# A change to a kernel

A Trainium2 kernel in Tile for eight cores. Each change is traced through the code before it is run; then its result is given, and at the end why.

## The inputs

From the reference program:

~~~python
D_MODEL = 1024
BATCH = 1
SEQ = 1024
DEPTH = 1
CHUNK = 64
MIX_WIDTH = D_MODEL
POOL_WIDTH = D_MODEL // 2
POOL_GROUPS = 4
POOL_GROUP_DIM = POOL_WIDTH // POOL_GROUPS
POOL_WINDOWS = (2, 4, 8, 16)
GDN_WIDTH = MIX_WIDTH - POOL_WIDTH
GDN_HEADS = 4
GDN_HEAD_DIM = GDN_WIDTH // GDN_HEADS
CONV_WIDTH = 4
D_FF = 4 * D_MODEL
EPS = 1e-6
IN_WIDTH = POOL_WIDTH + 4 * GDN_WIDTH + 2 * GDN_HEADS
kernel_name = "hybrid_pool_gdn_trunk"
_drawn_inputs = setup_float32
def setup_float32(seed: int = 0) -> dict:
    key = jax.random.key(0)
    ks = jax.random.split(key, 16)
    nrm = jax.random.normal
    H, Dh = GDN_HEADS, GDN_HEAD_DIM
    x = nrm(ks[0], (BATCH, SEQ, D_MODEL), jnp.float32)
    norm_mix = 1.0 + 0.02 * nrm(ks[1], (DEPTH, D_MODEL), jnp.float32)
    w_in = nrm(ks[2], (DEPTH, D_MODEL, IN_WIDTH), jnp.float32) * D_MODEL ** -0.5
    conv_w = nrm(ks[3], (DEPTH, CONV_WIDTH, 3 * GDN_WIDTH), jnp.float32) * CONV_WIDTH ** -0.5
    w_pool = nrm(ks[4], (DEPTH, POOL_GROUPS, POOL_GROUP_DIM, POOL_GROUP_DIM), jnp.float32) * POOL_GROUP_DIM ** -0.5
    pool_scale = 1.0 + 0.1 * nrm(ks[5], (DEPTH, POOL_WIDTH), jnp.float32)
    a_log = jnp.log(jax.random.uniform(ks[6], (DEPTH, H), jnp.float32, 1.0, 16.0))
    dt = jnp.exp(jax.random.uniform(ks[7], (DEPTH, H), jnp.float32, math.log(1e-3), math.log(1e-1)))
    dt_bias = dt + jnp.log(-jnp.expm1(-dt))
    gdn_norm = 1.0 + 0.02 * nrm(ks[8], (DEPTH, Dh), jnp.float32)
    w_out = nrm(ks[9], (DEPTH, MIX_WIDTH, D_MODEL), jnp.float32) * MIX_WIDTH ** -0.5
    norm_mlp = 1.0 + 0.02 * nrm(ks[10], (DEPTH, D_MODEL), jnp.float32)
    w_up = nrm(ks[11], (DEPTH, D_MODEL, D_FF), jnp.float32) * D_MODEL ** -0.5
    w_down = nrm(ks[12], (DEPTH, D_FF, D_MODEL), jnp.float32) * D_FF ** -0.5
    norm_final = 1.0 + 0.02 * nrm(ks[13], (D_MODEL,), jnp.float32)
    return {"x": x, "norm_mix": norm_mix, "w_in": w_in, "conv_w": conv_w, "w_pool": w_pool,
            "pool_scale": pool_scale, "a_log": a_log, "dt_bias": dt_bias, "gdn_norm": gdn_norm,
            "w_out": w_out, "norm_mlp": norm_mlp, "w_up": w_up, "w_down": w_down,
            "norm_final": norm_final}
def setup_float32(seed=0):
    import zlib
    import numpy as np
    out = dict(_drawn_inputs(seed))
    spreads = {}
    factors = {'norm_mix': 3.284,
     'gdn_norm': 20.044,
     'norm_mlp': 11.431,
     'norm_final': 20.313,
     'pool_scale': 2.874}
    for name, (base, spread) in spreads.items():
        noise = np.random.default_rng([zlib.crc32(name.encode()), seed]).standard_normal(out[name].shape)
        drawn = base * np.exp(spread * noise) if base else spread * noise
        out[name] = __import__('jax').numpy.asarray(drawn.astype(out[name].dtype))
    for name, factor in factors.items():
        out[name] = (out[name] * factor).astype(out[name].dtype)
    return out
def setup_inputs():
    return {k: jnp.asarray(v).astype(jnp.bfloat16) for k, v in setup_float32(0).items()}
~~~

## The kernel

This version passes the check below.

~~~python
import numpy as np
import ml_dtypes
import concourse.bass as bass
from concourse import mybir
F = mybir.ActivationFunctionType
A = mybir.AluOpType
BF = mybir.dt.bfloat16
F32 = mybir.dt.float32
G8 = [list(range(8))]
EPS = 1e-6
def input_shard_spec():
    ax = ("core_a", "core_b", "hbm")
    return {"w_up": (None, None, ax), "w_down": (None, ax, None), "norm_final": (ax,)}
def _tables():
    n = np.arange(128)
    part, free = n[:, None], n[None, :]
    ident = (part == free).astype(np.float32)
    neg = np.where(free > part, 0.0, -1e30).astype(np.float32)
    m0t = -((free > part) & (free // 8 == part // 8)).astype(np.float32)
    m0 = -((part > free) & (free // 8 == part // 8)).astype(np.float32)
    m1 = -((part > free) & (free // 32 == part // 32) & (free // 8 != part // 8)).astype(np.float32)
    m2 = -((part > free) & (free // 32 != part // 32)).astype(np.float32)
    table = np.stack([ident, neg, m0t, m0, m1, m2], axis=1).astype(ml_dtypes.bfloat16)
    upper = (part <= free).astype(np.float32)
    core = np.ones((8, 65), np.float32)
    core[0, 0] = 0.0
    for c in range(8):
        for g, w in enumerate((2, 4, 8, 16)):
            core[c, 1 + 16 * g:17 + 16 * g] = 1.0 / np.minimum(c * 128 + np.arange(16) + 1, w)
    return table, upper, core
def kernel(tc, ins, outs):
    nc = tc.nc
    table_np, upper_np, core_np = _tables()
    d_table = nc.inline_tensor(table_np, name="c_table")
    d_upper = nc.inline_tensor(upper_np, name="c_upper")
    d_core = nc.inline_tensor(core_np, name="c_core")
    x = ins["x"][0]
    w_in = ins["w_in"][0].rearrange("(k p) n -> p k n", p=128)
    nc.allow_non_contiguous_dma(reason="small parameter loads").__enter__()
    ET = mybir.EngineType
    pid = nc.sync.partition_id()
    nc.scalar.preload_act_table_set("natural_log_exp_and_others")
    with tc.sbuf_pool(name="sb", bufs=1) as sb, tc.psum_pool(name="ps", bufs=3) as ps:
        with tc.manual_schedule(engines={ET.PE, ET.SP, ET.Activation, ET.DVE}):
            share = {}
            for tag, bufs, names in (
                ("f2", 4, "k_ex v_ex q_ex zex rk ro junkh hT sqh hb"),
                ("b1", 6, "k_cv k_sg v_cv v_sg q_cv q_sg zc zs rkb og rob"),
                ("prj", 2, "k_pr v_pr q_pr"),
                ("wkat", 1, "wk aT"),
                ("dg", 3, "dg4 dg8 dg0"),
                ("u2t", 4, "u2_0 u2_1 u2_2 u2_3"),
            ):
                for nm_ in names.split():
                    share[nm_] = (tag, bufs)
            def T(shape, dt, name, tag=None, bufs=1):
                tag, bufs = share.get(name, (tag or name, bufs))
                return sb.tile(shape, dt, name=name, tag=tag, bufs=bufs)
            def P(tag, dt=F32):
                return ps.tile([128, 512] if dt == F32 else [128, 1024], dt, tag=tag, name="ps_" + tag, bufs=4 if tag == "l" else 2)
            tab = T([128, 6, 128], BF, "tab")
            nc.scalar.dma_start(out=tab[:], in_=d_table[:, :, :])
            ident = tab[:, 0, :]
            rows = T([56, 128], BF, "rows")
            rows2 = T([16, 128], BF, "rows2")
            nc.scalar.dma_start(out=rows[8:56, :], in_=ins["conv_w"][0].rearrange("j (t p) -> (j t) p", p=128))
            nc.scalar.dma_start(out=rows[0:8, :], in_=ins["norm_mix"][0].rearrange("(k p) -> k p", p=128))
            x_sb = T([128, 1024], BF, "x_sb")
            xh = T([16, 1024], BF, "xh")
            core = T([128, 65], F32, "core")
            nc.sync.dma_start(out=x_sb[:], in_=x[bass.ds(pid * 128, 128), :])
            nc.sync.dma_start(out=xh[:], in_=x[bass.ds(((pid + 7) % 8) * 128 + 112, 16), :])
            w_ab = T([128, 8, 8], BF, "w_ab")
            nc.sync.dma_start(out=w_ab[:], in_=w_in[:, :, 2560:2568])
            wk = T([128, 8, 512], BF, "wk")
            nc.sync.dma_start(out=wk[:, :, 0:256], in_=w_in[:, :, 1024:1280])
            nc.sync.dma_start(out=core[:], in_=d_core[bass.ds(pid, 1), :].to_broadcast([128, 65]))
            nc.sync.dma_start(out=wk[:, :, 256:512], in_=w_in[:, :, 1280:1536])
            al = T([128, 4], BF, "al")
            dtb = T([128, 4], BF, "dtb")
            nc.sync.dma_start(out=al[:], in_=ins["a_log"][:, :].to_broadcast([128, 4]))
            nc.sync.dma_start(out=dtb[:], in_=ins["dt_bias"][:, :].to_broadcast([128, 4]))
            upper = T([128, 128], F32, "upper")
            nc.sync.dma_start(out=upper[:], in_=d_upper[:, :])
            nc.sync.dma_start(out=rows2[0:4, :], in_=ins["pool_scale"][0].rearrange("(g p) -> g p", p=128))
            nc.sync.dma_start(out=rows2[4:5, :], in_=ins["gdn_norm"][:, :])
            nc.sync.dma_start(out=rows2[5:13, :], in_=ins["norm_mlp"][0].rearrange("(k p) -> k p", p=128))
            wv = T([128, 8, 512], BF, "wv")
            nc.sync.dma_start(out=wv[:], in_=w_in[:, :, 1536:2048])
            wq = T([128, 8, 512], BF, "wq")
            nc.sync.dma_start(out=wq[:], in_=w_in[:, :, 512:1024])
            wp = T([128, 8, 512], BF, "wp")
            nc.sync.dma_start(out=wp[:], in_=w_in[:, :, 0:512])
            wpool = T([128, 4, 128], BF, "wpool")
            nc.sync.dma_start(out=wpool[:], in_=ins["w_pool"][0].rearrange("g c d -> c g d"))
            wz = T([128, 8, 512], BF, "wz")
            nc.sync.dma_start(out=wz[:], in_=w_in[:, :, 2048:2560])
            wo = T([128, 8, 1024], BF, "wo")
            nc.sync.dma_start(out=wo[:], in_=ins["w_out"][0].rearrange("(k p) n -> p k n", p=128))
            wup = T([128, 8, 512], BF, "wup")
            nc.sync.dma_start(out=wup[:], in_=ins["w_up"][0].rearrange("(k p) n -> p k n", p=128))
            wdn = T([128, 4, 1024], BF, "wdn")
            nc.sync.dma_start(out=wdn[:], in_=ins["w_down"][0].rearrange("(k p) n -> p k n", p=128))
            wfb = T([128, 128], BF, "wfb")
            nc.sync.dma_start(out=wfb[:], in_=ins["norm_final"][:].unsqueeze(0).to_broadcast([128, 128]))
            ones_bf = T([128, 512], BF, "ones_bf")
            nc.gpsimd.memset(ones_bf[:], 1.0)
            ones = ones_bf[:, 0:128]
            epsb = T([128, 1], F32, "epsb")
            nc.gpsimd.memset(epsb[:], EPS)
            ones_f = T([128, 128], F32, "ones_f")
            nc.gpsimd.memset(ones_f[:], 1.0)
            mean_bf = T([128, 128], BF, "mean_bf")
            nc.gpsimd.memset(mean_bf[:], 1.0 / 128)
            epsq = T([128, 1], F32, "epsq")
            nc.gpsimd.memset(epsq[:], EPS * EPS * 128)
            Sall = T([128, 8, 64], BF, "Sall")
            nc.gpsimd.memset(Sall[:, 0, :], 0.0)
            def act(out, in_, func, **kw):
                return nc.scalar.activation(out=out, in_=in_, func=func, **kw)
            def stt(out, in0, scalar, in1, op0, op1, **kw):
                return nc.vector.scalar_tensor_tensor(out=out, in0=in0, scalar=scalar, in1=in1, op0=op0, op1=op1, **kw)
            def tt(out, in0, in1, op, eng=None):
                return (eng or nc.vector).tensor_tensor(out=out, in0=in0, in1=in1, op=op)
            def ts(out, in0, s1, s2, op0, op1=None, eng=None):
                kw = {} if op1 is None else {"op1": op1}
                return (eng or nc.vector).tensor_scalar(out=out, in0=in0, scalar1=s1, scalar2=s2, op0=op0, **kw)
            def cp(out, in_, dve):
                return nc.vector.tensor_copy(out=out, in_=in_) if dve else act(out, in_, F.Copy)
            mm = nc.tensor.matmul
            def tr(out, in_, idn):
                return nc.tensor.transpose(out=out, in_=in_, identity=idn)
            warm = P("l")
            def warm_up(n):
                for i in range(n):
                    mm(warm[:], lhsT=ones, rhs=ones_bf[:], start=True, stop=True)
            warm_up(3)
            par = T([128, 72], F32, "par")
            pp = P("g", BF)
            tr(pp[:, 0:56], rows[0:56, :], tab[0:56, 0, 0:56])
            nc.vector.tensor_copy(out=par[:, 0:56], in_=pp[:, 0:56])
            warm_up(5)
            def build_diag(t0, eng, lo=0, hi=16, d=None):
                d = d or T([128, 16, 128], BF, f"dg{t0}")
                for i in range(lo, hi):
                    j, h = divmod(i, 4)
                    c = 8 + j * 12 + t0 + h
                    ts(d[:, i, :], ident, par[:, c:c + 1], None, A.mult, eng=eng)
                return d
            dgk = build_diag(4, nc.vector, 0, 3)
            def build_diag_pool(t0):
                d = T([128, 16, 128], BF, f"dg{t0}")
                cols = par[:, 8:56].rearrange("p (j t) -> p j t", j=4)[:, :, t0:t0 + 4]
                for j in range(4):
                    tt(d[:, 4 * j:4 * j + 4, :], ident.unsqueeze(1).to_broadcast([128, 4, 128]), cols[:, j, :].unsqueeze(2).to_broadcast([128, 4, 128]), A.mult, eng=nc.gpsimd)
                return d
            dgv = build_diag_pool(8)
            dgq = build_diag_pool(0)
            ss = T([128, 4], F32, "ss")
            junk = T([128, 1024], BF, "junk")
            junkh = T([128, 1024], BF, "junkh")
            act(junk[:, 0:512], x_sb[:, 0:512], F.Square, accum_out=ss[:, 0:1])
            stt(junkh[:, 0:512], x_sb[:, 512:1024], 1.0, x_sb[:, 512:1024], A.mult, A.mult, accum_out=ss[:, 1:2])
            r = T([128, 4], F32, "r")
            tt(r[:, 0:1], ss[:, 0:1], ss[:, 1:2], A.add)
            act(r[:, 1:2], r[:, 0:1], F.Ln, scale=1.0 / 1024, bias=epsb[:])
            act(r[:, 2:3], r[:, 1:2], F.Exp, scale=-0.5)
            act(junk[0:16, 512:1024], xh[:, 0:512], F.Square, accum_out=ss[0:16, 2:3])
            stt(junkh[0:16, 512:1024], xh[:, 512:1024], 1.0, xh[:, 512:1024], A.mult, A.mult, accum_out=ss[0:16, 3:4])
            dr = T([128, 128], BF, "dr")
            ts(dr[:], ident, r[:, 2:3], None, A.mult)
            rh = T([16, 4], F32, "rh")
            tt(rh[:, 0:1], ss[0:16, 2:3], ss[0:16, 3:4], A.add)
            act(rh[:, 1:2], rh[:, 0:1], F.Ln, scale=1.0 / 1024, bias=epsb[0:16, :])
            act(rh[:, 2:3], rh[:, 1:2], F.Exp, scale=-0.5)
            drh = T([16, 16], BF, "drh")
            ts(drh[:], tab[0:16, 0, 0:16], rh[:, 2:3], core[0:16, 0:1], A.mult, A.mult)
            uT = T([128, 8, 144], BF, "uT")
            pA, pB, pH = P("g"), P("g"), P("l")
            for k in range(8):
                mm((pA if k < 4 else pB)[:, (k % 4) * 128:(k % 4) * 128 + 128], lhsT=x_sb[:, k * 128:(k + 1) * 128], rhs=dr[:], start=True, stop=True)
            warm_up(3)
            for k in range(8):
                mm(pH[:, k * 16:k * 16 + 16], lhsT=xh[:, k * 128:(k + 1) * 128], rhs=drh[:], start=True, stop=True)
            v4 = lambda p: p[:].rearrange("p (h t) -> p h t", h=4)
            tt(uT[:, 0:4, 16:144], v4(pA), par[:, 0:4].unsqueeze(2).to_broadcast([128, 4, 128]), A.mult)
            for k in range(4, 8):
                act(uT[:, k, 16:144], pB[:, (k % 4) * 128:(k % 4) * 128 + 128], F.Copy, scale=par[:, k:k + 1])
            tt(uT[:, :, 0:16], pH[:, 0:128].rearrange("p (k t) -> p k t", k=8), par[:, 0:8].unsqueeze(2).to_broadcast([128, 8, 16]), A.mult)
            warm_up(2)
        with tc.manual_schedule(engines={ET.PE, ET.SP}):
            def proj_mm(w, dst, h, lo=0, hi=8, off=0):
                for k in range(lo, hi):
                    mm(dst, lhsT=w[:, k, h * 128:(h + 1) * 128], rhs=uT[:, k, off:144], start=(k == 0), stop=(k == 7))
            def proj_gen(w, pr, dves):
                for hp in range(2):
                    p = P("g")
                    pv = p[:, 0:288].rearrange("p (h t) -> p h t", h=2)
                    for hh in range(2):
                        for q in range(2):
                            proj_mm(w, pv[:, hh, :], hp * 2 + hh, 4 * q, 4 * q + 4)
                            yield
                    cp(pr[:, 2 * hp:2 * hp + 2, :], pv, dves[hp])
            def conv_gen(dg, pr, cv, out, ex, sg, order=(0, 1)):
                for hp in order:
                    pc = P("g")
                    for hh in range(2):
                        h = hp * 2 + hh
                        for j in range(4):
                            mm(pc[:, hh * 128:(hh + 1) * 128], lhsT=dg[:, 4 * j + h, :], rhs=pr[:, h, 13 + j:141 + j], start=(j == 0), stop=(j == 3))
                        yield
                    sl = slice(hp * 256, hp * 256 + 256)
                    ts(cv[:, sl], pc[:, 0:256], -40.0, None, A.max)
                    act(ex[:, sl], cv[:, sl], F.Exp, scale=-1.0)
                    act(ex[:, sl], ex[:, sl], F.Ln, bias=1.0)
                    act(sg[:, sl], ex[:, sl], F.Exp, scale=-1.0)
                    tt(out[:, 2 * hp:2 * hp + 2, :].rearrange("p h t -> p (h t)"), cv[:, sl], sg[:, sl], A.mult)
            def tiles(nm):
                return (T([128, 4, 144], BF, nm + "_pr"), T([128, 512], BF, nm + "_cv"), T([128, 4, 128], BF, nm + "_T"), T([128, 512], F32, nm + "_ex"), T([128, 512], BF, nm + "_sg"))
            def run(gen, n=10 ** 6):
                for _ in range(n):
                    try:
                        next(gen)
                    except StopIteration:
                        return False
                return True
            pab = P("l")
            for k in range(8):
                mm(pab[:, 0:8], lhsT=uT[:, k, 16:144], rhs=w_ab[:, k, :], start=(k == 0), stop=(k == 7))
            expA = T([128, 4], F32, "expA")
            arg = T([128, 8], F32, "arg")
            t_a = T([128, 4], F32, "t_a")
            g = T([128, 4], F32, "g")
            sqb = T([128, 4], F32, "sqb")
            act(expA[:], al[:], F.Exp)
            tt(t_a[:], pab[:, 0:4], dtb[:], A.add)
            ts(arg[:, 4:8], pab[:, 4:8], -1.0, 40.0, A.mult, A.min)
            stt(arg[:, 0:4], t_a[:], -1.0, t_a[:], A.mult, A.min)
            act(arg[:], arg[:], F.Exp)
            act(arg[:], arg[:], F.Ln, bias=1.0)
            act(sqb[:], arg[:, 4:8], F.Exp, scale=-1.0)
            stt(g[:], t_a[:], 0.0, arg[:, 0:4], A.max, A.add)
            stt(g[:], g[:], -1.0, expA[:], A.mult, A.mult)
            ug = T([128, 4, 128], F32, "ug")
            dsb = T([128, 4, 128], BF, "dsb")
            for h in range(4):
                ts(ug[:, h, :], upper[:], g[:, h:h + 1], None, A.mult)
            tt(dsb[:], ident.unsqueeze(1).to_broadcast([128, 4, 128]), sqb[:].unsqueeze(2).to_broadcast([128, 4, 128]), A.mult, eng=nc.gpsimd)
            degl = T([128, 4, 128], BF, "degl")
            k_pr, k_cv, kT, k_ex, k_sg = tiles("k")
            gk = proj_gen(wk, k_pr, (True, False))
            run(gk, 4)
            build_diag(4, nc.vector, 3, 10, dgk)
            run(gk)
            build_diag(4, nc.vector, 10, 16, dgk)
            v_pr, v_cv, vT, v_ex, v_sg = tiles("v")
            gvp = proj_gen(wv, v_pr, (False, False))
            gck = conv_gen(dgk, k_pr, k_cv, kT, k_ex, k_sg)
            run(gck, 2)
            pgc = P("l")
            mm(pgc[:, 0:4], lhsT=upper[:], rhs=g[:], start=True, stop=True)
            gc = T([128, 4], F32, "gc")
            ngc = T([128, 4], F32, "ngc")
            run(gck, 2)
            run(gck)
            pg = P("l")
            pgv = pg[:].rearrange("p (h i) -> p h i", h=4)
            mm(pg[:], lhsT=ones_f[:], rhs=ug[:].rearrange("p h i -> p (h i)"), start=True, stop=True)
            run(gvp, 1)
            run(gvp, 2)
            kh = T([128, 4, 128], BF, "kh")
            sqk = T([128, 512], BF, "sqk")
            rk = T([128, 512], F32, "rk")
            rkb = T([128, 512], BF, "rkb")
            pns = [None, None]
            def k_norm_a(hp):
                sl = slice(hp * 256, hp * 256 + 256)
                kv = kT[:, 2 * hp:2 * hp + 2, :].rearrange("p h t -> p (h t)")
                tt(sqk[:, sl], kv, kv, A.mult)
                pns[hp] = P("l")
                mm(pns[hp][:, 0:256], lhsT=ones, rhs=sqk[:, sl], start=True, stop=True)
            def k_norm_b(hp):
                sl = slice(hp * 256, hp * 256 + 256)
                kv = kT[:, 2 * hp:2 * hp + 2, :].rearrange("p h t -> p (h t)")
                act(rk[:, sl], pns[hp][:, 0:256], F.Ln, bias=epsb[:])
                act(rkb[:, sl], rk[:, sl], F.Exp, scale=-0.5)
                tt(kh[:, 2 * hp:2 * hp + 2, :].rearrange("p h t -> p (h t)"), kv, rkb[:, sl], A.mult)
            EG = T([128, 512], BF, "EG")
            gl = T([128, 4], F32, "gl")
            egl = T([128, 4], F32, "egl")
            kds = T([128, 4], F32, "kds")
            nsbeg = T([128, 4], F32, "nsbeg")
            Dst = T([128, 4, 128], BF, "Dst")
            DT = T([128, 4, 128], BF, "DT")
            nc.vector.tensor_copy(out=gc[:], in_=pgc[:, 0:4])
            ts(ngc[:], pgc[:, 0:4], -1.0, None, A.mult)
            nc.vector.tensor_copy(out=gl[:], in_=pgv[:, :, 127])
            mm(pg[:], lhsT=ident, rhs=tab[:, 1, :].unsqueeze(1).to_broadcast([128, 4, 128]), start=False, stop=True, skip_group_check=True)
            for h in range(4):
                act(Dst[:, h, :], pgv[:, h, :], F.Exp, bias=ngc[:, h:h + 1])
            k_norm_a(0)
            psb = P("l")
            mm(psb[:], lhsT=ones, rhs=dsb[:].rearrange("p h i -> p (h i)"), start=True, stop=True)
            tt(DT[:], psb[:].rearrange("p (h i) -> p h i", h=4), Dst[:], A.mult)
            run(gvp, 2)
            def mask(i):
                return tab[:, 1 + i, :].unsqueeze(1).to_broadcast([128, 4, 128])
            k_norm_a(1)
            D0T = T([128, 4, 128], BF, "D0T")
            tt(D0T[:], DT[:], mask(1), A.mult)
            pdt = P("l", BF)
            for h in range(4):
                tr(pdt[:, h * 128:(h + 1) * 128], DT[:, h, :], ident)
            Dn = T([128, 4, 128], BF, "Dn")
            nc.vector.tensor_copy(out=Dn[:].rearrange("p h i -> p (h i)"), in_=pdt[:, 0:512])
            D0 = T([128, 4, 128], BF, "D0")
            tt(D0[:], Dn[:], mask(2), A.mult)
            D1 = T([128, 4, 128], BF, "D1")
            tt(D1[:], Dn[:], mask(3), A.mult, eng=nc.gpsimd)
            D2 = T([128, 4, 128], BF, "D2")
            tt(D2[:], Dn[:], mask(4), A.mult, eng=nc.gpsimd)
            for hp in range(2):
                k_norm_b(hp)
                run(gvp, 1)
            tt(kds[:], gl[:], gc[:], A.subtract)
            act(egl[:], gl[:], F.Exp)
            act(kds[:], kds[:], F.Exp)
            act(nsbeg[:], gc[:], F.Exp)
            stt(nsbeg[:], nsbeg[:], -1.0, sqb[:], A.mult, A.mult)
            L0T = T([128, 4, 128], BF, "L0T")
            L0 = T([128, 4, 128], BF, "L0")
            L0I = T([128, 4, 128], BF, "L0I")
            KK = T([128, 4, 128], BF, "KK")
            L1 = T([128, 4, 128], BF, "L1")
            L2 = T([128, 4, 128], BF, "L2")
            pks = []
            for hp in range(2):
                pk = P("l")
                pks.append(pk[:, 0:256].rearrange("p (h t) -> p h t", h=2))
                for hh in range(2):
                    mm(pks[hp][:, hh, :], lhsT=kh[:, 2 * hp + hh, :], rhs=kh[:, 2 * hp + hh, :], start=True, stop=True)
            idb2 = ident.unsqueeze(1).to_broadcast([128, 2, 128])
            for hp in range(2):
                hs = slice(2 * hp, 2 * hp + 2)
                cp(KK[:, hs, :], pks[hp], hp == 1)
                tt(L0T[:, hs, :], KK[:, hs, :], D0T[:, hs, :], A.mult)
                tt(L0[:, hs, :], KK[:, hs, :], D0[:, hs, :], A.mult)
            for hp in range(2):
                hs = slice(2 * hp, 2 * hp + 2)
                tt(L0I[:, hs, :], L0[:, hs, :], idb2, A.add)
                tt(L1[:, hs, :], KK[:, hs, :], D1[:, hs, :], A.mult, eng=nc.gpsimd)
            for h in range(4):
                ts(degl[:, h, :], ident, egl[:, h:h + 1], None, A.mult, eng=nc.gpsimd)
            for hp in range(2):
                hs = slice(2 * hp, 2 * hp + 2)
                tt(L2[:, hs, :], KK[:, hs, :], D2[:, hs, :], A.mult, eng=nc.gpsimd)
            Dinc = T([128, 4, 128], BF, "Dinc")
            tt(Dinc[:], Dst[:], ident.unsqueeze(1).to_broadcast([128, 4, 128]), A.add, eng=nc.gpsimd)
            run(gvp)
            rhs = T([128, 4, 256], BF, "rhs")
            kd = T([128, 4, 128], BF, "kd")
            ktok = T([128, 4, 128], BF, "ktok")
            def ktok_gen():
                pkt = P("g", BF)
                for h in range(4):
                    tr(pkt[:, h * 128:(h + 1) * 128], kh[:, h, :], ident)
                yield
                act(ktok[:].rearrange("p h t -> p (h t)"), pkt[:, 0:512], F.Copy)
                tt(rhs[:, :, 128:256], ktok[:], nsbeg[:].unsqueeze(2).to_broadcast([128, 4, 128]), A.mult, eng=nc.gpsimd)
                tt(kd[:], ktok[:], kds[:].unsqueeze(2).to_broadcast([128, 4, 128]), A.mult, eng=nc.gpsimd)
                yield
            def vtok_gen():
                pvt = P("g", BF)
                for h in range(4):
                    tr(pvt[:, h * 128:(h + 1) * 128], vT[:, h, :], ident)
                yield
                for h in range(4):
                    act(rhs[:, h, 0:128], pvt[:, h * 128:(h + 1) * 128], F.Copy, scale=sqb[:, h:h + 1])
                    if h % 2:
                        yield
            q_pr, q_cv, qT, q_ex, q_sg = tiles("q")
            ppr = T([128, 4, 144], F32, "ppr")
            pso = [T([128, 4, 144], F32, f"pso{i}") for i in range(2)]
            inv = T([128, 4, 128], F32, "inv")
            pl = T([128, 4, 128], BF, "pl")
            for gi, w in enumerate((2, 4, 8, 16)):
                nc.gpsimd.memset(inv[:, gi, 16:128], 1.0 / w)
            nc.gpsimd.tensor_copy(out=inv[:, :, 0:16], in_=core[:, 1:65].rearrange("p (g t) -> p g t", g=4))
            def pool_sums():
                prev = ppr
                for i, d in enumerate((1, 2, 4, 8)):
                    nx = pso[i % 2]
                    lo = 2 * d - 1
                    tt(nx[:, i:4, lo:144], prev[:, i:4, lo:144], prev[:, i:4, lo - d:144 - d], A.add, eng=nc.gpsimd)
                    tt(inv[:, i, :], nx[:, i, 16:144], inv[:, i, :], A.mult, eng=nc.gpsimd)
                    prev = nx
                tt(pl[:], inv[:], ppr[:, :, 16:144], A.subtract, eng=nc.gpsimd)
            def fill_gen():
                yield from ktok_gen()
                pg2 = P("g")
                mm(pg2[:], lhsT=ones_f[:], rhs=ug[:].rearrange("p h i -> p (h i)"), start=True, stop=True)
                act(EG[:], pg2[:], F.Exp)
                yield
                yield from conv_gen(dgv, v_pr, v_cv, vT, v_ex, v_sg)
                gp = proj_gen(wp, ppr, (False, False))
                for _ in range(6):
                    next(gp)
                    yield
                yield from vtok_gen()
                yield from gp
                pool_sums()
                yield from proj_gen(wq, q_pr, (False, False))
            fills = fill_gen()
            def link(hp, lv, prods, names, adds):
                pts = [P("l") for _ in prods]
                for n, prod in enumerate(prods):
                    for hh in range(2):
                        o = pts[n][:, hh * 128:hh * 128 + 128]
                        terms = prod(hh)
                        for i, (a, b) in enumerate(terms):
                            mm(o, lhsT=a, rhs=b, start=(i == 0), stop=(i == len(terms) - 1))
                outs_ = []
                for n, nm in enumerate(names):
                    t = T([128, 2, 128], BF, f"{nm}_{lv}_{hp}", tag=f"lk{hp}{n}" if lv < 8 else None, bufs=3 if lv < 8 else 1)
                    src_ = pts[n][:, 0:256].rearrange("p (h i) -> p h i", h=2)
                    if adds[n] is None:
                        cp(t[:], src_, (n == 0) if len(names) == 2 else (hp == 0))
                    else:
                        tt(t[:], src_, adds[n], A.add)
                    outs_.append(t)
                return outs_
            I = ident
            cur, TT_ = [None, None], [None, None]
            c0, c1 = [None, None], [None, None]
            for hp in range(2):
                a = lambda hh, t, hp=hp: t[:, 2 * hp + hh, :]
                c0[hp] = link(hp, 0, [lambda hh: [(a(hh, L0T), a(hh, L0))], lambda hh: [(a(hh, L0), a(hh, L0T))]], ["A2", "A2T"], [None, None])
                run(fills, 1)
            for hp in range(2):
                a = lambda hh, t, hp=hp: t[:, 2 * hp + hh, :]
                b2, b2t = c0[hp]
                c1[hp] = link(hp, 1, [lambda hh: [(b2t[:, hh, :], a(hh, L0I))], lambda hh: [(b2[:, hh, :], b2t[:, hh, :]), (I, I)]], ["X", "A4T"], [L0I[:, 2 * hp:2 * hp + 2, :], None])
                run(fills, 1)
            for hp in range(2):
                X, a4t = c1[hp]
                cur[hp] = link(hp, 2, [lambda hh: [(a4t[:, hh, :], X[:, hh, :])], lambda hh: [(X[:, hh, :], a4t[:, hh, :])]], ["T", "TT"], [None, None])
                run(fills, 1)
            for lv, L in ((3, L1), (6, L2)):
                NN, QX = [None, None], [None, None]
                for hp in range(2):
                    t_, tt_ = cur[hp]
                    NN[hp] = link(hp, lv, [lambda hh: [(tt_[:, hh, :], L[:, 2 * hp + hh, :])], lambda hh: [(L[:, 2 * hp + hh, :], tt_[:, hh, :])]], ["N", "NT"], [None, None])
                    run(fills, 1)
                for hp in range(2):
                    t_, tt_ = cur[hp]
                    n_, nt_ = NN[hp]
                    QX[hp] = link(hp, lv + 1, [lambda hh: [(nt_[:, hh, :], t_[:, hh, :])], lambda hh: [(n_[:, hh, :], nt_[:, hh, :]), (I, I)]], ["X", "Q2"], [t_[:], None])
                    run(fills, 1)
                for hp in range(2):
                    x_, q_ = QX[hp]
                    if lv == 6:
                        (TT_[hp],) = link(hp, 8, [lambda hh: [(x_[:, hh, :], q_[:, hh, :])]], ["TT"], [None])
                    else:
                        cur[hp] = link(hp, lv + 2, [lambda hh: [(q_[:, hh, :], x_[:, hh, :])], lambda hh: [(x_[:, hh, :], q_[:, hh, :])]], ["T", "TT"], [None, None])
                    run(fills, 1)
            VK = T([128, 4, 256], BF, "VK")
            for h in range(4):
                p = P("l")
                mm(p[:, 0:256], lhsT=TT_[h // 2][:, h % 2, :], rhs=rhs[:, h, :], start=True, stop=True)
                cp(VK[:, h, :], p[:, 0:256], h % 2 == 0)
            src = T([128, 8, 192], BF, "src")
            srcv = src[:].rearrange("p (h c) f -> p h c f", c=2)
            for hp in range(2):
                p, pb = P("l"), P("l")
                for hh in range(2):
                    h = 2 * hp + hh
                    mm(p[:, hh * 128:hh * 128 + 128], lhsT=ident, rhs=degl[:, h, :], start=True, stop=False)
                    mm(p[:, hh * 128:hh * 128 + 128], lhsT=VK[:, h, 128:256], rhs=kd[:, h, :], start=False, stop=True)
                for hh in range(2):
                    h = 2 * hp + hh
                    mm(pb[:, hh * 128:hh * 128 + 128], lhsT=kd[:, h, :], rhs=VK[:, h, 0:128], start=True, stop=True)
                hs = slice(2 * hp, 2 * hp + 2)
                nc.vector.tensor_copy(out=srcv[:, hs, 0, 0:128], in_=p[:, 0:256].rearrange("p (h f) -> p h f", h=2))
                act(srcv[:, hs, :, 128:192], pb[:, 0:256].rearrange("p (h c f) -> p h c f", h=2, c=2), F.Copy)
                nc.vector.tensor_copy(out=srcv[:, hs, 1, 0:128], in_=srcv[:, hs, 0, 0:128])
            dst = T([128, 8, 192], BF, "dst")
            with tc.collective(replica_groups=G8, shared_outs=[dst[:]], sems=1) as cc:
                inc = cc.remote_dma_broadcast_einops(dst[:], src[:], remote_sem=cc.sems[0], rearrange="R p S f -> S p R f")
                cc.wait_inc(cc.sems[0], inc, acquire=[dst[:]])
            mixT = T([128, 8, 128], BF, "mixT")
            sqq = T([128, 512], BF, "sqq")
            qd = T([128, 512], BF, "qd")
            aiT = T([128, 4, 128], BF, "aiT")
            QE = T([128, 512], BF, "QE")
            zc, zex = T([128, 512], BF, "zc"), T([128, 512], F32, "zex")
            zs, zg = T([128, 512], BF, "zs"), T([128, 512], BF, "zg")
            ph = [P("h"), P("h")]
            def hblk(c):
                return ph[c // 4][:, (c % 4) * 128:(c % 4) * 128 + 128]
            def proj_z(h):
                proj_mm(wz, pz[:, h * 128:(h + 1) * 128], h, 0, 8, 16)
            run(fills)
            pq = P("l", BF)
            tr(pq[:, 0:13], rows2[0:13, :], tab[0:13, 0, 0:13])
        with tc.manual_schedule(engines={ET.PE, ET.SP, ET.DVE}):
            qTf = qT[:].rearrange("p h t -> p (h t)")
            def step(c):
                p = P("l")
                mm(p[:, 0:64], lhsT=ident, rhs=dst[:, c, 128:192], start=True, stop=False)
                mm(p[:, 0:64], lhsT=dst[:, c, 0:128], rhs=Sall[:, c, :], start=False, stop=True)
                nc.vector.tensor_copy(out=Sall[:, c + 1, :], in_=p[:, 0:64])
            def conv_mm(hp):
                pc = P("g")
                for hh in range(2):
                    h = hp * 2 + hh
                    for j in range(4):
                        mm(pc[:, hh * 128:(hh + 1) * 128], lhsT=dgq[:, 4 * j + h, :], rhs=q_pr[:, h, 13 + j:141 + j], start=(j == 0), stop=(j == 3))
                sl = slice(hp * 256, hp * 256 + 256)
                ts(q_cv[:, sl], pc[:, 0:256], -40.0, None, A.max)
                act(q_ex[:, sl], q_cv[:, sl], F.Exp, scale=-1.0)
                act(q_ex[:, sl], q_ex[:, sl], F.Ln, bias=1.0)
                act(q_sg[:, sl], q_ex[:, sl], F.Exp, scale=-1.0)
            def q_mul(hp):
                sl = slice(hp * 256, hp * 256 + 256)
                tt(qTf[:, sl], q_cv[:, sl], q_sg[:, sl], A.mult)
            def z_exp(hp):
                sl = slice(hp * 256, hp * 256 + 256)
                ts(zc[:, sl], pz[:, sl], -40.0, None, A.max)
                act(zex[:, sl], zc[:, sl], F.Exp, scale=-1.0)
                act(zex[:, sl], zex[:, sl], F.Ln, bias=1.0)
                act(zs[:, sl], zex[:, sl], F.Exp, scale=-1.0)
            nc.vector.tensor_copy(out=par[:, 56:69], in_=pq[:, 0:13])
            nc.vector.tensor_copy(out=Sall[:, 1, :], in_=dst[:, 0, 128:192])
            step(1)
            conv_mm(0)
            step(2)
            conv_mm(1)
            step(3)
            pz = P("g")
            proj_z(0)
            step(4)
            proj_z(1)
            q_mul(0)
            step(5)
            for c in range(4):
                mm(hblk(c), lhsT=x_sb[:, c * 128:(c + 1) * 128], rhs=ident, start=(c % 4 == 0), stop=False, skip_group_check=True)
            q_mul(1)
            step(6)
            Sin = T([128, 8, 64], BF, "Sin")
            with tc.collective(replica_groups=G8, shared_outs=[Sin[:]], sems=1) as cc:
                inc = cc.remote_dma_broadcast_einops(Sin[:], Sall[:], remote_sem=cc.sems[0], rearrange="R p S f -> S p R f")
                cc.wait_inc(cc.sems[0], inc, acquire=[Sin[:]])
            pqk = P("g")
            for h in range(4):
                mm(pqk[:, h * 128:(h + 1) * 128], lhsT=kh[:, h, :], rhs=qT[:, h, :], start=True, stop=True)
            tt(qd[:], qTf, EG[:], A.mult)
            act(sqq[:], qTf, F.Square, scale=float((EPS * 128) ** 0.5))
            tt(aiT[:].rearrange("p h t -> p (h t)"), pqk[:], Dinc[:].rearrange("p h t -> p (h t)"), A.mult)
            proj_z(2)
            proj_z(3)
            pqe = P("l")
            for h in range(4):
                sl = slice(h * 128, h * 128 + 128)
                mm(pqe[:, sl], lhsT=ident, rhs=qd[:, sl], start=True, stop=False)
                mm(pqe[:, sl], lhsT=VK[:, h, 128:256], rhs=aiT[:, h, :], start=False, stop=True)
            z_exp(0)
            z_exp(1)
            nc.vector.tensor_copy(out=QE[:], in_=pqe[:])
            po = [P("l"), P("l")]
            for h in range(4):
                mm(po[h // 2][:, (h % 2) * 128:(h % 2) * 128 + 128], lhsT=VK[:, h, 0:128], rhs=aiT[:, h, :], start=(h % 2 == 0), stop=False, skip_group_check=True)
            for c in range(4, 8):
                mm(hblk(c), lhsT=x_sb[:, c * 128:(c + 1) * 128], rhs=ident, start=(c % 4 == 0), stop=False, skip_group_check=True)
            for hp in range(2):
                for hh in range(2):
                    h = 2 * hp + hh
                    mm(po[hp][:, hh * 128:hh * 128 + 128], lhsT=Sin[:, 2 * h:2 * h + 2, :], rhs=QE[:, h * 128:h * 128 + 128], start=False, stop=True, skip_group_check=True)
            pu = P("g")
            for gi in range(4):
                mm(pu[:, gi * 128:gi * 128 + 128], lhsT=wpool[:, gi, :], rhs=pl[:, gi, :], start=True, stop=True)
            sqo = T([128, 512], BF, "sqo")
            og = T([128, 512], BF, "og")
            ro = T([128, 512], F32, "ro")
            rob = T([128, 512], BF, "rob")
            pno = [None, None]
            for hp in range(2):
                sl = slice(hp * 256, hp * 256 + 256)
                act(sqo[:, sl], po[hp][:, 0:256], F.Square)
            tt(mixT[:, 0:4, :], pu[:].rearrange("p (h t) -> p h t", h=4), par[:, 56:60].unsqueeze(2).to_broadcast([128, 4, 128]), A.mult)
            for hp in range(2):
                sl = slice(hp * 256, hp * 256 + 256)
                stt(zg[:, sl], zc[:, sl], par[:, 60:61], zs[:, sl], A.mult, A.mult)
            def wo_part(ks, last):
                for c in range(8):
                    for k in ks:
                        mm(hblk(c), lhsT=wo[:, k, c * 128:(c + 1) * 128], rhs=mixT[:, k, :], start=False, stop=(last and k == ks[-1]), skip_group_check=True)
            for hp in range(2):
                sl = slice(hp * 256, hp * 256 + 256)
                pno[hp] = P("g")
                mm(pno[hp][:, 0:256], lhsT=ones, rhs=sqq[:, sl], start=True, stop=False)
                mm(pno[hp][:, 0:256], lhsT=mean_bf[:], rhs=sqo[:, sl], start=False, stop=True)
                act(ro[:, sl], pno[hp][:, 0:256], F.Ln, bias=epsq[:])
                act(rob[:, sl], ro[:, sl], F.Exp, scale=-0.5)
                tt(og[:, sl], po[hp][:, 0:256], zg[:, sl], A.mult)
            wo_part((0, 1, 2, 3), False)
            for hp in range(2):
                sl = slice(hp * 256, hp * 256 + 256)
                tt(mixT[:, 4 + 2 * hp:6 + 2 * hp, :].rearrange("p h t -> p (h t)"), og[:, sl], rob[:, sl], A.mult)
                wo_part((4 + 2 * hp, 5 + 2 * hp), hp == 1)
            u2 = [T([128, 8, 32], BF, f"u2_{j}") for j in range(4)]
            ua = [T([128, 8, 8, 32], BF, f"ua_{j}") for j in range(4)]
            hT = T([128, 8, 128], BF, "hT")
            sqh = T([128, 8, 128], BF, "sqh")
            for j in range(4):
                for b in range(2):
                    tt(u2[j][:, 4 * b:4 * b + 4, :], v4(ph[b])[:, :, 32 * j:32 * j + 32], par[:, 61 + 4 * b:65 + 4 * b].unsqueeze(2).to_broadcast([128, 4, 32]), A.mult)
            for b in range(2):
                act(hT[:, 4 * b:4 * b + 4, :], v4(ph[b]), F.Copy)
                act(sqh[:, 4 * b:4 * b + 4, :], hT[:, 4 * b:4 * b + 4, :], F.Square)
            with tc.collective(replica_groups=G8, shared_outs=[t[:] for t in ua], sems=4, stream="up") as cc:
                incs = [cc.remote_dma_broadcast_einops(ua[j][:], u2[j][:], remote_sem=cc.sems[j], repeat="R p k t -> S p R k t") for j in range(4)]
                for j in range(4):
                    cc.wait_inc(cc.sems[j], incs[j], acquire=[ua[j][:]])
            def aux():
                pt = P("l", BF)
                for k in range(8):
                    tr(pt[:, k * 128:(k + 1) * 128], hT[:, k, :], ident)
                hb = T([128, 1024], BF, "hb")
                nc.vector.tensor_copy(out=hb[:], in_=pt[:])
                pss = P("l")
                for k in range(8):
                    mm(pss[:, 0:1], lhsT=sqh[:, k, :], rhs=ones_bf[:, 0:1], start=(k == 0), stop=(k == 7))
                r2 = T([128, 1], F32, "r2")
                act(r2[:], pss[:, 0:1], F.Ln, scale=1.0 / 1024, bias=epsb[:])
                act(r2[:], r2[:], F.Exp, scale=-1.0)
                hc = T([128, 8, 128], BF, "hc")
                r2a = T([128, 8, 1], F32, "r2a")
                with tc.collective(replica_groups=G8, shared_outs=[hc[:], r2a[:]], sems=2, stream="aux") as cc:
                    i0 = cc.remote_dma_broadcast_einops(hc[:], hb[:].rearrange("p (s c) -> p s c", s=8), remote_sem=cc.sems[0], rearrange="R p S c -> S p R c")
                    i1 = cc.remote_dma_broadcast_einops(r2a[:], r2[:], remote_sem=cc.sems[1], repeat="R p f -> S p R f")
                    cc.wait_inc(cc.sems[0], i0, acquire=[hc[:]])
                    cc.wait_inc(cc.sems[1], i1, acquire=[r2a[:]])
                return hc, r2a
            aT = T([128, 4, 8, 128], BF, "aT")
            def up(j, fp):
                p = P("g")
                for ff in range(2):
                    f = fp * 2 + ff
                    for k in range(8):
                        mm(p[:, ff * 256:ff * 256 + 256], lhsT=wup[:, k, f * 128:(f + 1) * 128], rhs=ua[j][:, :, k, :], start=(k == 0), stop=(k == 7))
                rl = sb.tile([128, 2, 8, 32], BF, name="rl", bufs=2)
                act(rl[:].rearrange("p f r t -> p (f r t)"), p[:], F.Relu)
                tt(aT[:, fp * 2:fp * 2 + 2, :, 32 * j:32 * j + 32], rl[:], rl[:], A.mult)
            up(0, 0)
            hc, r2a = aux()
            for j in range(4):
                for fp in range(2):
                    if (j, fp) != (0, 0):
                        up(j, fp)
            out = outs[0][0]
            rcv = [T([128, 4, 8, 128], BF, "rcv0", tag="wv"), T([128, 4, 8, 128], BF, "rcv1", tag="wq")]
            ga = [T([128, 4, 8, 65], F32, "ga0", tag="wp"), T([128, 4, 8, 65], F32, "ga1", tag="wz")]
        with tc.manual_schedule(engines={ET.PE, ET.SP, ET.Activation, ET.DVE}), tc.collective(replica_groups=G8, shared_outs=[t[:] for t in rcv + ga], sems=16, stream="tail") as cc:
            fins = [None] * 8
            rfs = [None] * 8
            def down(R):
                part = sb.tile([128, 1024], BF, name="part", tag="dg", bufs=3)
                for n in range(2):
                    sl = slice(n * 512, n * 512 + 512)
                    p = P("l")
                    for k in range(4):
                        mm(p[:], lhsT=aT[:, k, R, :], rhs=wdn[:, k, sl], start=(k == 0), stop=(k == 3))
                    cp(part[:, sl], p[:], R == 7 and n == 1)
                dst_ = rcv[R // 4][:, R % 4]
                inc = cc.remote_dma_broadcast_einops(dst_, part[:].rearrange("p (s c) -> p s c", s=8), remote_sem=cc.sems[2 * R], rearrange="R p S c -> S p R c")
                cc.wait_inc(cc.sems[2 * R], inc, acquire=[dst_])
            def gather(R, between):
                q = rcv[R // 4][:, R % 4]
                a4 = sb.tile([128, 4, 128], BF, name="a4", bufs=2)
                a2 = sb.tile([128, 2, 128], BF, name="a2", bufs=2)
                a1 = sb.tile([128, 128], BF, name="a1", bufs=2)
                y = sb.tile([128, 128], F32, name="y", bufs=2)
                msg = sb.tile([128, 65], F32, name="msg", bufs=3)
                tt(a4[:], q[:, 0:4, :], q[:, 4:8, :], A.add)
                between()
                tt(a2[:], a4[:, 0:2, :], a4[:, 2:4, :], A.add)
                tt(a1[:], a2[:, 0, :], a2[:, 1, :], A.add)
                stt(y[:], a1[:], r2a[:, R, :], hc[:, R, :], A.mult, A.add)
                act(junk[:, 0:128], y[:], F.Square, accum_out=msg[:, 64:65])
                tt(msg[:, 0:64].bitcast(BF), y[:], wfb[:], A.mult)
                dst_ = ga[R // 4][:, R % 4]
                inc = cc.remote_dma_broadcast_einops(dst_, msg[:], remote_sem=cc.sems[2 * R + 1], repeat="R p f -> S p R f")
                cc.wait_inc(cc.sems[2 * R + 1], inc, acquire=[dst_])
            def final_a(R):
                q = ga[R // 4][:, R % 4]
                rf = rfs[R] = sb.tile([128, 1], F32, name="rf", bufs=3)
                nc.vector.tensor_reduce(out=rf[:], in_=q[:, :, 64], axis=mybir.AxisListType.X, op=A.add)
                act(rf[:], rf[:], F.Ln, scale=1.0 / 1024, bias=epsb[:])
                act(rf[:], rf[:], F.Exp, scale=-0.5)
            def final_b(R):
                if R < 0:
                    return
                q = ga[R // 4][:, R % 4]
                fin = sb.tile([128, 8, 128], BF, name="fin", tag="f2", bufs=4)
                ts(fin[:], q[:, :, 0:64].bitcast(BF), rfs[R][:], None, A.mult)
                nc.sync.dma_start(out=out[R * 128:(R + 1) * 128, :], in_=fin[:].rearrange("p s c -> p (s c)"))
            for i in range(9):
                if i < 8:
                    down(i)
                if i >= 1:
                    gather(i - 1, lambda: final_b(i - 3))
                if i >= 2:
                    final_a(i - 2)
            final_b(6)
            final_a(7)
            final_b(7)
~~~

## The check

Each version is built for the chip and then run in the instruction-level simulator with its race detector on. The run must end, and the outputs must be finite and agree with the reference within bounds. A version can fail by a data race, a semaphore race, a deadlock, NaN or inf, wrong values, a read of memory that it has not written, or a refusal by the build. The simulator fills memory that was never written with NaN and refuses most reads of bytes that still belong to an earlier tile. Tile gives a tile its slot at its first write; tiles of one tag take their slots in the order in which the code first writes them, while other ready work may be reordered; a deadlock over slots is found when the kernel is built.

## Change 1, to the kernel above

~~~diff
--- before.py
+++ after.py
@@ -408,7 +408,6 @@
                     yield
                 yield from vtok_gen()
                 yield from gp
-                pool_sums()
                 yield from proj_gen(wq, q_pr, (False, False))
             fills = fill_gen()
             def link(hp, lv, prods, names, adds):
@@ -487,6 +486,7 @@
             with tc.collective(replica_groups=G8, shared_outs=[dst[:]], sems=1) as cc:
                 inc = cc.remote_dma_broadcast_einops(dst[:], src[:], remote_sem=cc.sems[0], rearrange="R p S f -> S p R f")
                 cc.wait_inc(cc.sems[0], inc, acquire=[dst[:]])
+            pool_sums()
             mixT = T([128, 8, 128], BF, "mixT")
             sqq = T([128, 512], BF, "sqq")
             qd = T([128, 512], BF, "qd")
~~~

### Trace

1. The diff has two hunks.
 - Hunk 1 deletes `pool_sums()` from `fill_gen`, between `yield from gp` and `yield from proj_gen(wq, q_pr, (False, False))`.
 - Hunk 2 adds the call after the `dst` collective block and before `mixT = T(...)`. The call emits nine GpSimd `tensor_tensor` instructions on `ppr`, `pso0`, `pso1`, `inv` and `pl`. Shapes, tags, PSUM tiles and semaphores are unchanged.

2. What the moved block reads. Its first trip is i=0, d=1, lo=1: `tt(nx[:, i:4, lo:144], prev[:, i:4, lo:144], prev[:, i:4, lo - d:144 - d], ...)` with `prev = ppr`. It reads `ppr[:, 0:4, 1:144]` and `ppr[:, 0:4, 0:143]`, so all four groups. The second trip (i=1, d=2, lo=3) reads `pso0[:, 1:4, 1:144]`. The last trip (i=3, d=8, lo=15) reads `pso0[:, 3:4, 7:144]`, and then `pl` reads `ppr[:, :, 16:144]`. All operands are SBUF, so GpSimd may use them; the Trainium skill's PSUM page bars it only from PSUM.

3. Who writes `ppr`? Only `gp = proj_gen(wp, ppr, (False, False))`. Each hp yields four times (2 hh x 2 q), and `cp(pr[:, 2 * hp:2 * hp + 2, :], pv, dves[hp])` follows the fourth yield. Hence the hp=0 copy is emitted on `gp`'s fifth `next`, and the hp=1 copy, which writes groups 2 and 3, only on the ninth `next`, the one that ends the generator. Question: has that ninth call happened before the new call site?

4. Count of the calls. `run(fills, 1)` is one `next`. The level 0, 1 and 2 loops give 2 + 2 + 2 = 6. Each of lv=3 and lv=6 gives three loops of two, 6 apiece. The total is 18. The VK loop, the `src` loop and the collective call no fill. The draining `run(fills)` stands after `proj_z` is defined, which is below the new `pool_sums()`.

5. Count of the yields.
 - `ktok_gen` takes 1 and 2.
 - The `EG` piece takes 3.
 - `conv_gen` has two hp with two yields each: 4 to 7.
 - The loop `for _ in range(6)` takes 8 to 13. At 12 it emits the hp=0 copy, and at 13 it stands on `gp`'s sixth yield.
 - `vtok_gen` yields once after the transposes and at h=1 and h=3: 14, 15, 16.
 - `yield from gp` has `gp`'s seventh and eighth yields left: 17 and 18.

 After 18 calls the generator rests on `gp`'s eighth yield. The last four wp matmuls are emitted, but `cp(ppr[:, 2:4, :], ...)` is not; it needs call 19.

6. In the old place, call 19 emitted that copy first, then `pool_sums()`, then the first wq matmuls. In the new place, call 19 comes from `run(fills)`, after the sums. Could the scheduler put the ACT copy ahead of them? Dependencies follow the traced accesses: the sums are traced first, so the later copy is a write after a read and is held behind them. It cannot supply the data.

7. What do the bytes hold? `ppr = T([128, 4, 144], F32, "ppr")` has its own tag with one buffer, and `share` does not list it. Its slot is taken at the hp=0 copy, which covers bytes 0 to 1151 of each partition's 2304. Bytes 1152 to 2303, groups 2 and 3, have no writer before the sum. No earlier tile uses that tag. The first add therefore reads never-written memory, which the simulator has filled with NaN.

8. Consequence: groups 2 and 3 of `pso0` take the fill, then `inv` and `pl`. The matmuls `mm(pu[...], lhsT=wpool[:, gi, :], rhs=pl[:, gi, :], ...)` carry it to `mixT[:, 2:4, :]` and through `wo_part` to every output column.

9. Remaining places. `inv` is filled by memsets and by the `core` copy, both traced before the sums, so those reads are covered. The PSUM "g" tile pending at call 18 keeps its slot until its copy; the next traced "g" request is the first wq tile, after that copy. Could the new order deadlock? The sums need the hp=0 copy and `inv`, the late copy needs the sums, and the sums do not need the copy: no cycle. `pl` is first read by the `pu` matmuls, after the sums. These points close.

10. Ranking: the read of unwritten `ppr[:, 2:4, :]` is certain, since it comes from trace order and not from timing. It is met at the first pool add, before any NaN reaches an output. The forecast is a failure by a read of memory never written, with NaN spreading as its consequence.

Verdict before the run: it reads memory that it has not written, or goes out of bounds (chance of passing: 3 in 100).

### Result

The version read memory that it had not written, or went out of bounds.

~~~text
concourse.bass_interp.WorkerFailure: Worker process crashed during simulation: 1 (exit code 1), 2 (exit code 1), 3 (exit code 1), 4 (exit code 1), 5 (exit code 1), 6 (exit code 1), 7 (exit code 1), 8 (exit code 1)
Worker 1 raised RuntimeError: Attempt to read data for sbuf tensor ppr_493 (id: 95) accessed memory that's partially uninitialized
(The other workers' errors are in this exception's `raised`, and on stderr.)
~~~

## Trying a fix

Steps 5 to 7 found this fault: "sbuf tensor ppr_493", "partially uninitialized", is `ppr` with groups 2 and 3 unwritten after 18 fill calls. Call 19 must come before `pool_sums()`; one `run(fills, 1)` at the new place supplies it. The other numbers identify workers and the tensor.

~~~diff
--- before.py
+++ after.py
@@ -487,4 +487,5 @@
                 inc = cc.remote_dma_broadcast_einops(dst[:], src[:], remote_sem=cc.sems[0], rearrange="R p S f -> S p R f")
                 cc.wait_inc(cc.sems[0], inc, acquire=[dst[:]])
+            run(fills, 1)
             pool_sums()
             mixT = T([128, 8, 128], BF, "mixT")
~~~

Call 19 emits `cp(ppr[:, 2:4, :], ...)`, then four wq matmuls into a "g" tile, and stops. The sums are traced after the copy and wait for it, so all of `ppr` is written. The later `run(fills)` drains the rest. The "g" request follows the last wp copy as before, and `q_pr` is still written after the old `prj` readers, so no new slot cycle appears. A second hidden fault is unlikely. Chance of passing: 94 in 100.

The patched version passed the check.

The run confirms that one more fill call before the sums closes the fault; the patched version was not run on a chip. The patch cures it and keeps the sums after the `dst` collective. It gives up only the later trace place of one copy and four wq matmuls. The same call could stand before that collective (not run). "The other numbers identify workers and the tensor" leaves out the exit codes.

## Why change 1 failed

In straight code a read depends for its data on writes traced before it. A copy traced after the reader is ordered behind it and cannot feed it. The rule comes from the code and Tile's dependency tracking. Before the change, `yield from gp` stood directly above the sums inside the generator, so `gp` had ended, with its last copy traced, however the fills were counted out. A chip would be harmed too: stale SBUF bytes would reach `pl`, `mixT` and the output (not run).

The trace in hindsight. The forecast was right. Steps 4, 5 and 7 decided it, and their counts and sizes hold on a recount. The stop came at the read itself, before any NaN could travel as step 8 describes, so that spread stays not run. The pass of the patched version, in which the copy is traced before the sums, agrees with step 6's ordering. It showed no second fault, as step 9 expected.

To carry over. When a call is moved relative to a generator that is advanced in counted steps, count the `next` calls up to the new place and check that every write whose data the moved call reads is already traced, including one emitted only after the final yield.
